# A change to a kernel

A Trainium2 kernel in raw Bass. Each change is traced through the code before it is run; then its result is given, and at the end why.

## The inputs

From the reference program:

~~~python
D_MODEL = 2048
BATCH = 1
SEQ = 256
DEPTH = 1
CONV_CH = 1024
CONV_K = 31
N_HEADS = 8
QK_NOPE = 128
QK_ROPE = 64
V_HEAD = 128
QK_HEAD = QK_NOPE + QK_ROPE
Q_LORA = 768
KV_LORA = 512
ATTN_CH = N_HEADS * V_HEAD
MIX_WIDTH = CONV_CH + ATTN_CH
IN_COLS = 2 * CONV_CH + Q_LORA + KV_LORA + QK_ROPE
ROPE_THETA = 10000.0
Q_BLOCK = 128
D_FF = ((8 * D_MODEL // 3 + 255) // 256) * 256
EPS = 1e-6
POOL_WIDTH = D_MODEL // 2
POOL_WINDOWS = (2, 4, 8, 16)
POOL_GROUP = POOL_WIDTH // len(POOL_WINDOWS)
LRU_WIDTH = D_MODEL // 2
LRU_HEADS = 8
LRU_HEAD_DIM = LRU_WIDTH // LRU_HEADS
CONV_WIDTH = 4
LRU_C = 8.0
MIX_WIDTH_2 = POOL_WIDTH + LRU_WIDTH
IN_PROJ_WIDTH = POOL_WIDTH + 2 * LRU_WIDTH
PEER_HEADS = 8
PEER_N_KEYS = 128
PEER_N_EXPERTS = PEER_N_KEYS * PEER_N_KEYS
PEER_D_KEY = 256
PEER_HALF = PEER_D_KEY // 2
PEER_TOPK = 16
PEER_CHUNK = 128
_drawn_inputs = setup_inputs
def setup_inputs(seed=0):
    out = dict(first_inputs(seed))
    for name, value in second_inputs(seed + 1).items():
        if name != "x":
            out[name + "_2"] = value
    return out
def setup_inputs(seed=0):
    import zlib
    import numpy as np
    out = dict(_drawn_inputs(seed))
    spreads = {}
    factors = {'conv_ln_b': 3.154,
     'norm1_g_2': 3.928,
     'pool_b_2': 7.617,
     'pool_scale_2': 18.987,
     'conv_b_2': 12.506,
     'gate_a_b_2': 64.0,
     'gate_x_b_2': 50.406,
     'norm2_g_2': 30.272,
     'norm_f_g_2': 7.851}
    for name, (base, spread) in spreads.items():
        noise = np.random.default_rng([zlib.crc32(name.encode()), seed]).standard_normal(out[name].shape)
        drawn = base * np.exp(spread * noise) if base else spread * noise
        out[name] = __import__('jax').numpy.asarray(drawn.astype(out[name].dtype))
    for name, factor in factors.items():
        out[name] = (out[name] * factor).astype(out[name].dtype)
    return out
~~~

## The kernel

This version passes the check below. Parts that the changes do not touch are left out, as marked.

~~~python
from contextlib import ExitStack
import numpy as np
import concourse.bass as bass
from concourse import mybir
ALU = mybir.AluOpType
ACT = mybir.ActivationFunctionType
AX = mybir.AxisListType
F32 = mybir.dt.float32
F32R = mybir.dt.float32r
I32 = mybir.dt.int32
U32 = mybir.dt.uint32
P = 128
S = 256
TT = S // P
D = 2048
DT = D // P
# ... lines 17 to 30 left out
POOL_WINDOWS = (2, 4, 8, 16)
WMAX = max(POOL_WINDOWS)
LRU_C = 8.0
LCONV = 4
PH = 8
NKEY = 128
# ... lines 37 to 44 stand in the diff
CG = 256
HCH = 16
CHUNKS = [(c, min(HCH, FT - c)) for c in range(0, FT, HCH)]
def unit_plan():
    seq = [("in1", 26, True), ("kraw", 1, False), ("uq", HEADS, False), ("ukv", HEADS // 2, False), ("out1", 16, True)]
    for j, (_, n) in enumerate(CHUNKS):
# ... lines 51 to 57 left out
        for _ in range(n):
# ... lines 59 to 66 left out
UNIT0, PIECE0, PLAIN0, FREE, LOADS = unit_plan()
NORMS = (("q", QLT), ("kv", KVT), ("ln", CT), ("conv", CT), ("attn", 8), ("post", 16),
         ("ffn", 16), ("postf", 16), ("n1", 16), ("n2", 16))
NI = {name: n for n, (name, _) in enumerate(NORMS)}
# ... lines 71 to 82 left out
def param_columns():
    at, col = {}, 0
# ... lines 85 to 89 left out
def build(nc, A, out):
    PC, NPARAM = param_columns()
    n_param_dmas = sum(len(t) for t in PARAM_TILES)
    with ExitStack() as ctx:
        def sem(name):
            return ctx.enter_context(nc.semaphore(name))
        base = -(-nc.sbuf_base // 64) * 64
        place = {}
        at = base
        for name, words in (("raw", RING * UNIT), ("whi", 4 * 1024), ("wlo", 4 * 1024), ("xhi", DT * S), ("xlo", DT * S),
                            ("res", DT * S), ("tmp", DT * S), ("mix", DT * S), ("arena", 10240), ("rest", 4736)):
            place[name] = at
            at += words * 4
        def sb(name, region, start, shape, dt=F32):
            return nc.alloc_sbuf_tensor_at(name, shape, dt, offset=place[region] + 4 * start)
        raw = sb("raw", "raw", 0, [P, RING, UNIT])
        whi = sb("whi", "whi", 0, [P, 4, KU, P], F32R)
        wlo = sb("wlo", "wlo", 0, [P, 4, KU, P], F32R)
        xhi = sb("xhi", "xhi", 0, [P, DT, S], F32R)
        xlo = sb("xlo", "xlo", 0, [P, DT, S], F32R)
        res = sb("res", "res", 0, [P, DT, S])
        tmp = sb("tmp", "tmp", 0, [P, DT, S])
        mix = sb("mix", "mix", 0, [P, DT, S])
        r_at = [0]
        def keep(name, shape, dt=F32):
            n = int(np.prod(shape[1:]))
            t = sb(name, "rest", r_at[0], shape, dt)
            r_at[0] += -(-n // 8) * 8
            assert r_at[0] <= 4736
            return t
        par = keep("par", [P, NPARAM])
        ident = keep("ident", [P, P])
        ones = keep("ones", [P, P])
        rotT = keep("rotT", [P, P])
        freq_row = keep("freq_row", [1, P])
        mask = keep("mask", [P, 3, P])
        meansq = keep("meansq", [P, S])
        invms = keep("invms", [P, S])
        rstd = keep("rstd", [P, S])
        small = keep("small", [P, 64])
# ... lines 130 to 137 stand in the diff
        sq_sum = keep("sq_sum", [P, 2, S])
        sq_r = keep("sq_r", [P, 2, 2, S])
        CPAD = CONV_K - 1
        prow = sb("prow", "tmp", 0, [P, len(PARAM_TILES), P])
        xin = sb("xin", "mix", 0, [P, TT, D])
        xn = sb("xn", "arena", 0, [P, TT, D])
        xsq = sb("xsq", "xlo", 0, [P, TT, D])
# ... lines 145 to 165 left out
        l_x = sb("l_x", "arena", 2176, [P, 8, LPAD + S])
        l_i = sb("l_i", "arena", 2176, [P, 8, S])
        l_gelu = sb("l_gelu", "arena", 4248, [P, 8, S])
        l_xc = sb("l_xc", "arena", 6296, [P, 8, S])
        win = sb("win", "arena", 8344, [P, WMAX + S])
        win2 = sb("win2", "arena", 8616, [P, WMAX + S])
        edge = sb("edge", "arena", 8888, [P, len(POOL_WINDOWS), WMAX])
# ... lines 173 to 199 stand in the diff
        pos_in = sem("pos_in")
        slot_full = [sem(f"slot_full{n}") for n in range(RING)]
        w_hi = sem("w_hi")
        w_lo = sem("w_lo")
        piece_used = sem("piece_used")
        plain_used = sem("plain_used")
# ... lines 206 to 221 left out
        norm_inv = sem("norm_inv")
# ... lines 223 to 253 left out
        zgain_in = sem("zgain_in")
        rstd_T = sem("rstd_T")
        rstd_tok = sem("rstd_tok")
# ... lines 257 to 279 left out
        tok_T = sem("tok_T")
        tok_r = sem("tok_r")
        key_T = sem("key_T")
        key_ready = sem("key_ready")
        wq_ready = sem("wq_ready")
        sc_done = sem("sc_done")
        sc_ready = sem("sc_ready")
        sel_max = sem("sel_max")
# ... lines 288 to 299 stand in the diff
        fin_out = sem("fin_out")
        stored = sem("stored")
        dve_step = sem("dve_step")
        const_step = sem("const_step")
        def landed(unit):
# ... lines 305 to 323 left out
        def in2_unit(g):
            name, first = ("in2a", 0) if g < 8 else ("in2b", 8) if g < 11 else ("in2c", 11)
# ... lines 326 to 328 left out
        def _(sp):
            for t in range(TT):
                sp.dma_start(xin[:, t, :], A["x"][0, t * P:(t + 1) * P, :]).then_inc(x_in[t], 16)
            def slot_free(unit, i=None, step=0):
# ... lines 333 to 336 left out
                if i is None:
                    sp.wait_ge(s, count)
                else:
                    sp.wait_ge(s, i * step + (count - step))
# ... lines 341 to 345 left out
            def group(unit, w, cols):
                for half in range(2):
                    slot_free(unit + half)
                    split_unit(unit + half, block_of(w, half * KU, KU, cols))
            def groups(unit, n, parts, halves_first=False):
                for m in range(4):
                    j, half = (m % 2, m // 2) if halves_first else (m // 2, m % 2)
                    w, cols, step, k0, k = parts[j]
# ... lines 354 to 384 left out
            for a in range(2):
                sp.dma_start(plain(u, DT, 2, ROPE)[:, :, a, :], block_of(A["w_in"], 0, DT, c, ROPE))\
                    .then_inc(slot_full[u % RING], 16)
            for m in range(HEADS):
# ... lines 389 to 391 left out
                for a in range(2):
                    for at, c, m in ((a * NOPE, 0, NOPE), (2 * NOPE + a * ROPE, NOPE, ROPE)):
                        src = block_of(A["w_uq"], half * QLT // 2, QLT // 2, (2 * n + a) * QK + c, m)
                        sp.dma_start(w[:, :, at:at + m], src).then_inc(slot_full[u % RING], 16)
            for n in range(HEADS // 2):
# ... lines 397 to 399 left out
                sp.dma_start(plain(u, KVT, c), block_of(A["w_ukv"], 0, KVT, n * c, c)).then_inc(slot_full[u % RING], 16)
# ... lines 401 to 410 left out
            for n, w in enumerate(("gate_a_w_2", "gate_x_w_2")):
                u = UNIT0["gates"] + n
                slot_free(u)
                sp.dma_start(plain(u, 8, P), A[w][0].rearrange("h p c -> p h c")).then_inc(slot_full[u % RING], 16)
            for n in range(8, 12):
                if n == 11:
                    u = UNIT0["pool"]
                    slot_free(u)
                    sp.dma_start(plain(u, 4, 2, 2 * P), A["pool_w_2"][0].rearrange("g (k p) c -> p g k c", p=P))\
                        .then_inc(slot_full[u % RING], 16)
                group(in2_unit(n), A["w_in_2"], IN2_COLS[n])
            groups(UNIT0["out2"], 4, [(A["w_out_2"], j * CG, 2 * CG, 0, KU) for j in range(2)])
            for n, w in enumerate(("peer_keys1_2", "peer_keys2_2")):
                u = UNIT0["keys"] + n
# ... lines 425 to 440 stand in the diff
            steps = [0]
            def link(ins):
                steps[0] += 1
                ins.then_inc(const_step, 1)
                pool.wait_ge(const_step, steps[0])
# ... lines 446 to 466 left out
            nc.gpsimd.memset(halfpi[:], float(np.pi / 2)).then_inc(const_ready, 1)
# ... lines 468 to 470 left out
            for m, name in enumerate(WIDE):
# ... lines 472 to 477 left out
                nc.gpsimd.tensor_tensor(sq_sum[:], a, b, ALU.add).then_inc(sq_added, 1)
                pool.wait_ge(sq_added, 7 * m + 1)
                with pool.Fori(1, 4) as i:
                    for j in range(2):
                        pool.wait_ge(norm_sq, i * 2 + (n + j + 1))
                        pool.sem_inc(pool_step, 1)
                        a = sq_r[:, j] if sq is None else two_tiles(sq, j, i)
                        nc.gpsimd.tensor_tensor(sq_sum[:], sq_sum[:], a, ALU.add).then_inc(sq_added, 1)
                        pool.wait_ge(sq_added, i * 2 + (7 * m + j))
                        pool.sem_inc(pool_step, 1)
                if name in POOL_LO:
                    u, n = UNIT0[POOL_LO[name]], PIECE0[POOL_LO[name]]
                    for q in range(4):
                        w = raw[:, (u + q // 2) % RING, 0:KU * CG].rearrange("p (k f c) -> p k f c", k=KU, f=2)
# ... lines 492 to 513 stand in the diff
            pe.wait_ge(const_ready, 2)
            def x_tiles(src, t, f4, bank):
                for f in range(4):
                    c = (f4 * 4 + f) * P
                    last = nc.tensor.transpose(bank[:, f * P:(f + 1) * P], src[:, t, c:c + P], ident[:])
                return last
            for n in range(8):
                t, f4 = n // 4, n % 4
# ... lines 522 to 524 left out
                x_tiles(xin, t, f4, pg[n % 3]).then_inc(x_T, 1)
# ... lines 526 to 531 left out
            for n in range(8):
                t, f4 = n // 4, n % 4
# ... lines 534 to 536 left out
                x_tiles(xn, t, f4, pl[1 + n % 3]).then_inc(xn_T, 1)
            def norm_total(n, sq):
                tiles = NORMS[n][1]
                if n:
                    pe.wait_ge(norm_inv, n)
# ... lines 542 to 546 left out
            def wide_total(name):
                n = NI[name]
                pe.wait_ge(norm_inv, n)
                pe.wait_ge(sq_added, 7 * (WIDE.index(name) + 1))
                mm(pnorm, ones[:], sq_sum[:, 0, :], start=True, stop=False)
                mm(pnorm, ones[:], sq_sum[:, 1, :], start=False, stop=True).then_inc(norm_sum, 1)
# ... lines 553 to 567 left out
            def group(piece, banks, rest=None, **k):
                half_group(piece, 0, banks, **k)
                if rest:
                    pe.wait_ge(*rest)
                half_group(piece + 2, 1, banks, **k)
            PAIRS = (pl[0:2], pl[2:4])
# ... lines 574 to 659 left out
            for hd in range(HEADS):
# ... lines 661 to 674 left out
                mm(pg[1 + hd % 2][:, P:S], v_tok[:, 1, v], probT[:, b + S:b + S + P], start=False, stop=True,
                   skip_group_check=True).then_inc(o_done, 1)
# ... lines 677 to 723 left out
            pe.sem_inc(plain_used, 2)
# ... lines 725 to 728 left out
            pe.wait_ge(slot_full[u % RING], landed(u))
# ... lines 730 to 741 left out
            pe.sem_inc(plain_used, 1)
# ... lines 743 to 749 left out
            for n in range(4):
                u = UNIT0["keys"] + n // 2
                pe.wait_ge(slot_full[u % RING], landed(u))
                if n == 3:
                    pe.wait_ge(key_ready, 1)
                for f in range(4):
                    last = nc.tensor.transpose(pg[n % 3][:, f * P:(f + 1) * P], plain(u, PH, P)[:, n % 2 * 4 + f, :], ident[:])
                last.then_inc(key_T, 1)
            pe.wait_ge(key_T, 4)
# ... lines 759 to 799 stand in the diff
            def copy(o, i):
                return nc.scalar.activation(o, i, ACT.Copy)
            def four(bank):
                return bank[:].rearrange("p (a b) -> p a b", a=4)
            def two(bank):
                return bank[:].rearrange("p (a b) -> p a b", a=2)
            def norm_squares(n, src, sq):
                tiles = NORMS[n][1]
                for t in range(0, tiles, 4):
                    e = min(t + 4, tiles)
                    activation(sq[:, t:e, :], src[:, t:e, :], ACT.Square).then_inc(norm_sq, 1)
            def norm_root(n):
                act.wait_ge(norm_inv, n + 1)
                if n:
                    act.wait_ge(norm_out, tiles_before(n))
                activation(rstd[:], invms[:], ACT.Sqrt).then_inc(norm_rstd, 1)
            def weights_hi(unit, piece, k=KU, i=None, step=0, halves=(0, 1)):
                for half in halves:
                    u = unit + half
                    act.wait_ge(slot_full[u % RING], landed(u) if i is None else i * (2 * step) + landed(u))
                    w = raw[:, u % RING, 0:k * CG].rearrange("p (k f c) -> p k f c", k=k, f=2)
                    for f in range(2):
                        n = piece + 2 * half + f
                        if n >= 4:
                            act.wait_ge(piece_used, n - 3 if i is None else i * step + (n - 3))
                        copy(whi[:, n % 4, 0:k, :], w[:, :, f, :]).then_inc(w_hi, 1)
            def input_hi(ready, gain):
                for t4 in range(0, DT, 4):
# ... lines 828 to 831 left out
                    for t in (t4, t4 + 2):
                        activation(tmp[:, t:t + 2, :], res[:, t:t + 2, :], ACT.Square).then_inc(norm_sq, 1)
            for t in range(TT):
                act.wait_ge(x_in[t], 16)
                activation(xsq[:, t, :], xin[:, t, :], ACT.Square, accum_out=x_stat[:, t:t + 1]).then_inc(x_sq, 1)
                for f4 in range(4):
                    n = 4 * t + f4
                    act.wait_ge(x_T, n + 1)
                    copy(res[:, f4 * 4:f4 * 4 + 4, t * P:(t + 1) * P], four(pg[n % 3])).then_inc(res_ready, 1)
# ... lines 841 to 866 left out
            PAIRS = (pl[0:2], pl[2:4])
# ... lines 868 to 911 left out
            def exponentials(hd):
# ... lines 913 to 917 left out
                activation(prob[:, b:b + P], score[:, b:b + P], ACT.Exp, bias=small[:, m:m + 1],
                           accum_out=small[:, m + 2:m + 3]).then_inc(exp_ready, 1)
                activation(prob[:, b + P:b + 3 * P], score[:, b + P:b + 3 * P], ACT.Exp, bias=small[:, m + 1:m + 2],
                           accum_out=small[:, m + 3:m + 4]).then_inc(exp_ready, 1)
# ... lines 922 to 950 left out
            def layer(name, turns, ready, dst, sq):
                u, n = UNIT0[name], PIECE0[name]
                def out(g, i=None):
                    done = n + 6 if g == 0 and i is None else n + 4 * (g + 1)
# ... lines 955 to 1039 left out
            for hd in range(8):
                activation(l_r[:, hd, :], l_r[:, hd, :], ACT.Exp, scale=small[:, 8 + hd:9 + hd]).then_inc(decay, 1)
# ... lines 1042 to 1049 left out
            act.wait_ge(piece_used, PIECE0["out2"])
            for t in range(0, DT, 4):
                act.wait_ge(*((pool_y, t + 4) if t < 8 else (lru_y, t - 4)))
                copy(xhi[:, t:t + 4, :], mix[:, t:t + 4, :]).then_inc(x_hi, 1)
# ... lines 1054 to 1056 left out
            def query_input(g, i=None):
                act.wait_ge(z_scaled, g + 1 if i is None else i * 2 + (g + 1))
                copy(two_tiles(zhi, g, i), two_tiles(mix, g, i)).then_inc(z_hi, 1)
                if g >= 2 or i is not None:
                    k = 7 * WIDE.index("n2") + g - 2
                    act.wait_ge(sq_added, max(k, 7 * WIDE.index("n2") + 1) if i is None else i * 2 + k)
                activation(sq_r[:, g % 2], two_tiles(res, g, i), ACT.Square).then_inc(norm_sq, 1)
# ... lines 1064 to 1073 left out
                query_input(0, i)
            weights_hi(UNIT0["wq"], PIECE0["wq"])
            query_input(7)
            for n in range(4):
                act.wait_ge(key_T, n + 1)
                copy(keysT[:, 4 * n:4 * n + 4, :], four(pg[n % 3])).then_inc(key_ready, 1)
            norm_root(NI["n2"])
# ... lines 1081 to 1114 stand in the diff
        def _(dve):
            V = nc.vector
            steps = [0]
            def link(ins):
                steps[0] += 1
                ins.then_inc(dve_step, 1)
                dve.wait_ge(dve_step, steps[0])
            def norm_inverse(n, d):
# ... lines 1123 to 1126 left out
                V.reciprocal(invms[:], meansq[:]).then_inc(norm_inv, 1)
# ... lines 1128 to 1135 left out
            def weights_lo(unit, piece, k=KU, i=None, step=0, between=None, halves=(0, 1)):
                for half in halves:
                    u = unit + half
                    w = raw[:, u % RING, 0:k * CG].rearrange("p (k f c) -> p k f c", k=k, f=2)
                    for f in range(2):
                        n = piece + 2 * half + f
                        dve.wait_ge(w_hi, n + 1 if i is None else i * step + (n + 1))
                        V.tensor_tensor(wlo[:, n % 4, 0:k, :], w[:, :, f, :], whi[:, n % 4, 0:k, :].bitcast(F32), ALU.subtract)\
                            .then_inc(w_lo, 1)
                        if between:
                            between()
# ... lines 1147 to 1158 left out
            c_ = cosT[:]
# ... lines 1160 to 1171 left out
            for n in range(8):
                t, f4 = n // 4, n % 4
# ... lines 1174 to 1307 left out
            for c, (t0, n) in enumerate(CHUNKS):
                u, pc = UNIT0[f"gu{c}"], PIECE0[f"gu{c}"]
                def scale_gates(i=None):
                    k = pairs + 1
                    done = pc + 6 if i is None and c == 0 else pc + 4
# ... lines 1313 to 1350 left out
                def down_out(g, i=None):
                    dve.wait_ge(piece_used, pd + 4 * (g + 1) if i is None else i * 8 + (pd + 4 * (g + 1)))
                    for f in range(2):
                        t = 2 * g + f
                        d = tmp[:, t, :] if i is None else tmp[:, bass.ds(i * 4 + t, 1), :].rearrange("p a b -> p (a b)")
                        bank = pl[2 * (g % 2) + f][:, 0:S]
# ... lines 1357 to 1420 left out
            def pool_group(g):
                w = POOL_WINDOWS[g]
                dve.wait_ge(in2_ready, 2 + 4 + g + 1)
                for f in (2 * g, 2 * g + 1):
                    cur, other, spare, step = p_u[:, f, :], win[:], win2[:], 1
                    while step < w:
                        link(V.tensor_tensor(other[:, step:], cur[:, step:], cur[:, 0:WMAX + S - step], ALU.add))
                        cur, other, spare, step = other, spare, other, 2 * step
# ... lines 1429 to 1475 left out
            def out2_out(g, i=None):
# ... lines 1477 to 1482 left out
                dve.wait_ge(out2_ready, 2 + g + 1 if i is None else i * 2 + (2 + g + 1))
# ... lines 1484 to 1487 left out
            def query_input(g, i=None):
                dve.wait_ge(z_hi, g + 1 if i is None else i * 2 + (g + 1))
# ... lines 1490 to 1505 left out
            def wide(ap, axis, shape):
                return ap.unsqueeze(axis).broadcast_to(shape)
            def best(sets):
                for s, rest, v, ix in sets:
                    last = V.max(v[:, 0:8], s)
                link(last)
                for s, rest, v, ix in sets:
                    V.max_index(ix[:, 0:8], v[:, 0:8], s)
                    last = V.match_replace(rest, v[:, 0:8], s, NEG)
                link(last)
                for s, rest, v, ix in sets:
                    last = V.max(v[:, 8:16], rest)
                link(last)
# ... lines 1519 to 1616 stand in the diff
                dve.sem_inc(fin_inv, 1)
# ... lines 1618 to 1625 stand in the diff
        'conv_b_2', 'gate_a_w_2', 'gate_a_b_2', 'gate_x_w_2', 'gate_x_b_2', 'lru_lambda_2', 'w_out_2', 'norm2_g_2',
        'peer_wq_2', 'peer_keys1_2', 'peer_keys2_2', 'peer_u_2', 'peer_v_2', 'norm_f_g_2']
def kernel(**inputs):
    import concourse.bacc as bacc
    from concourse.bass_utils import run_bass_kernel_spmd
# ... lines 1631 to 1640 left out
~~~

## The check

Each version is built for the chip and then run in the instruction-level simulator with its race detector on. The run must end, and the outputs must be finite and agree with the reference within bounds. A version can fail by a data race, a semaphore race, a deadlock, NaN or inf, wrong values, a read of memory that it has not written, or a refusal by the build. The simulator fills memory that was never written with NaN and refuses most reads of bytes that still belong to an earlier tile.

## Change 1, to the kernel above

~~~diff
--- before.py
+++ after.py
@@ -37,8 +37,31 @@
 TOPK = 16
 HSLOTS = TT * TOPK
 SLOTS = PH * HSLOTS
-GR = 4
 NEG = -3.0e38
+HROWS = PH * TOPK
+def row_order():
+    order = [("u", 0, n, k) for n in range(PH) for k in range(TOPK)]
+    for n in range(PH):
+        for k in range(TOPK):
+            order += [("u", 1, n, k), ("v", 0, n, k)]
+    return order + [("v", 1, n, k) for n in range(PH) for k in range(TOPK)]
+ROW_ORDER = row_order()
+ROW_AT = {what: j for j, what in enumerate(ROW_ORDER)}
+ROWS_FIRST = 5
+ROWS_ALL = 17
+ROWS_GROW = 80
+def row_buffers():
+    before, uses, plan = {}, {}, []
+    ring = list(range(ROWS_FIRST))
+    for j in range(len(ROW_ORDER)):
+        if j == ROWS_GROW:
+            ring = list(range(ROWS_FIRST, ROWS_ALL)) + ring[j % ROWS_FIRST:] + ring[:j % ROWS_FIRST]
+        b = ring[j % ROWS_FIRST if j < ROWS_GROW else (j - ROWS_GROW) % ROWS_ALL]
+        uses[b] = uses.get(b, 0) + 1
+        plan.append((b, uses[b], before.get(b, 0)))
+        before[b] = j + 1
+    return plan
+ROW_PLAN = row_buffers()
 RING = 4
 UNIT = 2048
 KU = 8
@@ -130,8 +153,6 @@
         x_stat = keep("x_stat", [P, 6])
         halfpi = keep("halfpi", [P, 1])
         iota16 = keep("iota16", [P, TOPK])
-        idx_r = keep("idx_r", [P, GR], I32)
-        w_r = keep("w_r", [P, HSLOTS])
         gate = keep("gate", [P, SLOTS])
         expert = keep("expert", [P, SLOTS], I32)
         dots = keep("dots", [P, SLOTS])
@@ -173,27 +194,33 @@
         p_d = tmp[:, 0:8, :]
         l_m = tmp[:, 8:16, :]
         l_r = mix[:, 8:16, :]
-        zc = sb("zc", "arena", 0, [P, TT, D])
-        acc = sb("acc", "arena", TT * D, [P, TT, D])
-        keysT = sb("keysT", "arena", 2 * TT * D, [P, 2 * PH, NKEY])
+        acc = sb("acc", "arena", 0, [P, TT, D])
+        keysT = sb("keysT", "arena", TT * D, [P, 2 * PH, NKEY])
+        gain_d = sb("gain_d", "arena", TT * D + 2 * PH * NKEY, [P, D])
         zhi = sb("zhi", "tmp", 0, [P, DT, S], F32R)
         zlo = sb("zlo", "mix", 0, [P, DT, S], F32R)
-        row = [sb(f"row{n}", ("res", "xlo")[n // 2], n % 2 * D, [P, D]) for n in range(GR)]
-        qh = sb("qh", "xhi", 0, [P, 2, 2, S])
-        sc = sb("sc", "xhi", 1024, [P, 2, 4, NKEY])
-        work = sb("work", "xhi", 2048, [P, 4, NKEY])
-        cand = sb("cand", "xhi", 2560, [P, TT, TOPK * TOPK])
-        cand2 = sb("cand2", "xhi", 3072, [P, TT, TOPK * TOPK])
-        top_v = sb("top_v", "xhi", 3584, [P, 4, TOPK])
-        top_i = sb("top_i", "xhi", 3648, [P, 4, TOPK], U32)
-        top_f = sb("top_f", "xhi", 3712, [P, 4, TOPK])
-        ctop = sb("ctop", "xhi", 3776, [P, TT, TOPK])
-        cpos = sb("cpos", "xhi", 3808, [P, TT, TOPK], U32)
-        cposi = sb("cposi", "xhi", 3840, [P, 2, TT, TOPK], I32)
-        cposf = sb("cposf", "xhi", 3904, [P, 2, TT, TOPK])
-        gain_f = sb("gain_f", "raw", 0, [P, D])
-        pl = [ctx.enter_context(nc.psum_tensor(f"pl{n}", [P, 512], F32)) for n in range(4)]
-        pg = [ctx.enter_context(nc.psum_tensor(f"pg{n}", [P, 512], F32)) for n in range(4)]
+        homes = [("xlo", 0), ("xlo", D), ("arena", 10240 - D), ("res", 0), ("res", D)]
+        homes += [("raw", n * UNIT) for n in range(RING)]
+        homes += [(region, n * D) for region in ("whi", "wlo", "tmp", "mix") for n in range(2)]
+        row = [sb(f"row{n}", region, start, [P, D]) for n, (region, start) in enumerate(homes)]
+        qh = sq_r
+        sc0 = sb("sc0", "xhi", 0, [P, 2, 2, NKEY])
+        sc1 = sb("sc1", "xhi", 512, [P, PH, 2, NKEY])
+        work = sb("work", "xhi", 2560, [P, 2, NKEY])
+        cand = sb("cand", "xhi", 2816, [P, TOPK * TOPK])
+        cand2 = sb("cand2", "xhi", 3072, [P, TOPK * TOPK])
+        top_v = sb("top_v", "xhi", 3328, [P, 2, TOPK])
+        top_i = sb("top_i", "xhi", 3360, [P, 2, TOPK], U32)
+        top_f = sb("top_f", "xhi", 3392, [P, 2, TOPK])
+        ctop = sb("ctop", "xhi", 3424, [P, TOPK])
+        cpos = sb("cpos", "xhi", 3440, [P, TOPK], U32)
+        cposi = sb("cposi", "xhi", 3456, [P, 2, TOPK], I32)
+        cposf = sb("cposf", "xhi", 3488, [P, 2, TOPK])
+        pl_all = ctx.enter_context(nc.psum_tensor("pl", [P, 2048], F32))
+        pg_all = ctx.enter_context(nc.psum_tensor("pg", [P, 2048], F32))
+        pl = [pl_all[:, n * 512:(n + 1) * 512] for n in range(4)]
+        pg = [pg_all[:, n * 512:(n + 1) * 512] for n in range(4)]
+        z_at = (pg_all, pl_all)
         pnorm = pg[3][:, 0:S]
         x_in = [sem(f"x_in{t}") for t in range(TT)]
         par_in = sem("par_in")
@@ -288,12 +315,14 @@
         sel_exp = sem("sel_exp")
         sel_ready = sem("sel_ready")
         gain_in = sem("gain_in")
-        idx_copied = sem("idx_copied")
         pool_step = sem("pool_step")
-        row_full = [sem(f"row_full{n}") for n in range(GR)]
+        row_full = [sem(f"row_full{n}") for n in range(ROWS_ALL)]
         row_used = sem("row_used")
         act_ready = sem("act_ready")
-        w_copied = sem("w_copied")
+        weight_ready = sem("weight_ready")
+        sc1_ready = sem("sc1_ready")
+        z_ready = sem("z_ready")
+        acc_step = [sem(f"acc_step{t}") for t in range(TT)]
         fin_sq = sem("fin_sq")
         fin_inv = sem("fin_inv")
         fin_rstd = sem("fin_rstd")
@@ -425,16 +454,15 @@
                 slot_free(u)
                 sp.dma_start(plain(u, PH, P), A[w][0].rearrange("h p c -> p h c")).then_inc(slot_full[u % RING], 16)
             sp.wait_ge(lru_y, 8)
-            for t in range(TT):
-                sp.dma_start(zc[:, t, :], A["norm2_g_2"].broadcast_to([P, D])).then_inc(zgain_in, 16)
+            sp.dma_start(gain_d[:], A["norm2_g_2"].broadcast_to([P, D])).then_inc(zgain_in, 16)
             groups(UNIT0["wq"], 4, [(A["peer_wq_2"], j * CG, 2 * CG, 0, KU) for j in range(2)])
-            sp.wait_ge(w_lo, FREE[-1][1])
-            sp.dma_start(gain_f[:], A["norm_f_g_2"].rearrange("(a n) -> a n", a=1).broadcast_to([P, D])).then_inc(gain_in, 16)
+            sp.wait_ge(z_ready, TT)
+            sp.dma_start(gain_d[:], A["norm_f_g_2"].rearrange("(a n) -> a n", a=1).broadcast_to([P, D])).then_inc(gain_in, 16)
             for t in range(TT):
                 for half in range(2):
                     c = slice(half * D // 2, (half + 1) * D // 2)
                     sp.wait_ge(fin_out, 2 * t + half + 1)
-                    sp.dma_start(out[0, t * P:(t + 1) * P, c], zc[:, t, c]).then_inc(stored, 16)
+                    sp.dma_start(out[0, t * P:(t + 1) * P, c], acc[:, t, c]).then_inc(stored, 16)
             sp.wait_ge(stored, 2 * 16 * TT)
         @block.gpsimd
         def _(pool):
@@ -492,22 +520,20 @@
                         pool.wait_ge(w_hi, n + q + 1)
                         nc.gpsimd.tensor_tensor(wlo[:, (n + q) % 4], w[:, :, q % 2, :], whi[:, (n + q) % 4].bitcast(F32),
                                                 ALU.subtract).then_inc(w_lo, 1)
-            for n, table in enumerate(("peer_u_2", "peer_v_2")):
-                with pool.Fori(0, PH) as hd:
-                    for j in range(HSLOTS):
-                        done = n * SLOTS + j
-                        if n == 0 and j % TOPK == 0:
-                            pool.wait_ge(sel_ready, hd * TT + (j // TOPK + 1))
-                            pool.sem_inc(pool_step, 1)
-                        pool.wait_ge(row_used, hd * HSLOTS + (done + 1))
-                        pool.sem_inc(pool_step, 1)
-                        nc.gpsimd.tensor_copy(idx_r[:, j % GR:j % GR + 1], expert[:, bass.ds(hd * HSLOTS + j, 1)])\
-                            .then_inc(idx_copied, 1)
-                        pool.wait_ge(idx_copied, hd * HSLOTS + (done + 1))
-                        pool.sem_inc(pool_step, 1)
-                        nc.gpsimd.indirect_dma_start(row[j % GR][:], None, A[table][0],
-                                                     bass.IndirectOffsetOnAxis(ap=idx_r[:, j % GR:j % GR + 1], axis=0))\
-                            .then_inc(row_full[j % GR], 16)
+            for j, (table, t, n, k) in enumerate(ROW_ORDER):
+                b, _, used = ROW_PLAN[j]
+                if table == "u" and k == 0:
+                    pool.wait_ge(sel_ready, t * PH + n + 1)
+                if j == 3:
+                    pool.wait_ge(tok_r, 8)
+                if j == ROWS_GROW:
+                    pool.wait_ge(sc1_ready, PH)
+                if used:
+                    pool.wait_ge(row_used, used)
+                at = t * HROWS + n * TOPK + k
+                nc.gpsimd.indirect_dma_start(row[b][:], None, A["peer_u_2" if table == "u" else "peer_v_2"][0],
+                                             bass.IndirectOffsetOnAxis(ap=expert[:, at:at + 1], axis=0))\
+                    .then_inc(row_full[b], 16)
         @block.tensor
         def _(pe):
             mm = nc.tensor.matmul
@@ -759,41 +785,59 @@
             pe.sem_inc(plain_used, 2)
             wide_total("n2")
             pe.wait_ge(z_lo, 8)
-            def peer_scores(j, i=None):
-                pe.wait_ge(wq_ready, j + 3 if i is None else i * 2 + (j + 3))
-                if i is not None:
-                    pe.wait_ge(sc_ready, i * 2 + (j - 1))
+            def queries(n):
+                bank, first = pl[n % 2], PIECE0["wq"] + 4 * n
+                pe.wait_ge(wq_ready, n + 1)
+                for half in range(2):
+                    for f in range(2):
+                        m = first + 2 * half + f
+                        q = bank[:, f * S:(f + 1) * S]
+                        pe.wait_ge(w_hi, m + 1)
+                        for t in range(KU):
+                            x = half * KU + t
+                            mm(q, whi[:, m % 4, t, :], zhi[:, x, :], start=(half == 0 and f == 0 and t == 0), stop=False,
+                               skip_group_check=True)
+                            mm(q, whi[:, m % 4, t, :], zlo[:, x, :], start=False, stop=False, skip_group_check=True)
+                        pe.wait_ge(w_lo, m + 1)
+                        for t in range(KU):
+                            last = mm(q, wlo[:, m % 4, t, :], zhi[:, half * KU + t, :], start=False,
+                                      stop=(half == 1 and t == KU - 1), skip_group_check=True)
+                        last.then_inc(piece_used, 1)
+            def peer_scores(n):
+                pe.wait_ge(wq_ready, n + 3)
+                if n >= 2:
+                    pe.wait_ge(sc1_ready, n - 1)
                 for m in range(4):
                     t, half = m // 2, m % 2
-                    n = half * PH + j
-                    keys = keysT[:, n, :] if i is None else keysT[:, bass.ds(i * 2 + n, 1), :].rearrange("p a b -> p (a b)")
-                    last = mm(pg[j][:, m * P:(m + 1) * P], qh[:, j, half, t * P:(t + 1) * P], keys, start=True, stop=True)
+                    last = mm(pl[2 + n % 2][:, m * P:(m + 1) * P], qh[:, n % 2, half, t * P:(t + 1) * P], keysT[:, half * PH + n, :],
+                              start=True, stop=True)
                 last.then_inc(sc_done, 1)
-            pe.wait_ge(wq_ready, 1)
-            group(PIECE0["wq"], PAIRS[0], xh=zhi, xl=zlo)
+            queries(0)
             pe.wait_ge(key_ready, 4)
             peer_scores(0)
             for t in range(TT):
-                last = nc.tensor.transpose(pl[2][:, t * P:(t + 1) * P], rstd[:, t * P:(t + 1) * P], ident[:])
+                last = nc.tensor.transpose(pl[3][:, t * P:(t + 1) * P], rstd[:, t * P:(t + 1) * P], ident[:])
             last.then_inc(rstd_T, 1)
+            pe.wait_ge(norm_inv, NI["n2"] + 1)
             for m in range(8):
                 t, f4 = m // 4, m % 4
-                if m >= 2:
+                if m == 4:
+                    pe.wait_ge(rstd_tok, 1)
+                elif m == 5:
+                    pe.wait_ge(sc1_ready, 1)
+                elif m >= 6:
                     pe.wait_ge(tok_r, m - 1)
+                bank = pg[f4] if t == 0 else pl[3 - m % 2]
                 for f in range(4):
-                    last = nc.tensor.transpose(pg[1 + m % 2][:, f * P:(f + 1) * P],
+                    last = nc.tensor.transpose(bank[:, f * P:(f + 1) * P],
                                                res[:, f4 * 4 + f, t * P:(t + 1) * P], ident[:])
                 last.then_inc(tok_T, 1)
-            pe.wait_ge(rstd_tok, 1)
-            pe.wait_ge(wq_ready, 2)
-            group(PIECE0["wq"] + 4, PAIRS[1], xh=zhi, xl=zlo)
+            queries(1)
             pe.wait_ge(tok_r, 8)
             peer_scores(1)
-            with pe.Fori(1, PH // 2) as i:
-                for j in range(2):
-                    pe.wait_ge(wq_ready, i * 2 + (j + 1))
-                    group(PIECE0["wq"] + 4 * j, PAIRS[j], xh=zhi, xl=zlo, i=i, step=8)
-                    peer_scores(j, i)
+            for n in range(2, PH):
+                queries(n)
+                peer_scores(n)
         @block.scalar
         def _(act):
             activation = nc.scalar.activation
@@ -1081,34 +1125,47 @@
             def score_copy(n):
                 act.wait_ge(sc_done, n + 1)
                 if n >= 2:
-                    act.wait_ge(sel_max, TT * (n - 1))
-                copy(sc[:, n % 2], four(pg[n % 2])).then_inc(sc_ready, 1)
-            def gate_exp(n):
-                act.wait_ge(sel_max, TT * (n + 1))
-                g = gate[:, n * HSLOTS:(n + 1) * HSLOTS]
+                    act.wait_ge(sel_max, n - 1)
+                bank = four(pl[2 + n % 2])
+                copy(sc0[:, n % 2], bank[:, 0:2]).then_inc(sc_ready, 1)
+                copy(sc1[:, n], bank[:, 2:4]).then_inc(sc1_ready, 1)
+            def gate_exp(t, n):
+                act.wait_ge(sel_max, t * PH + n + 1)
+                at = t * HROWS + n * TOPK
+                g = gate[:, at:at + TOPK]
                 activation(g, g, ACT.Exp).then_inc(sel_exp, 1)
+            def gelu_dots(t, half):
+                act.wait_ge(row_used, ROW_AT["u", t, half * 4 + 3, TOPK - 1] + 1)
+                at = t * HROWS + half * 4 * TOPK
+                d = dots[:, at:at + 4 * TOPK]
+                activation(d, d, ACT.Gelu_apprx_tanh).then_inc(act_ready, 1)
             weights_hi(UNIT0["wq"] + 2, PIECE0["wq"] + 4)
             score_copy(0)
             act.wait_ge(rstd_T, 1)
-            copy(small[:, 56:56 + TT], pl[2][:, 0:TT * P].rearrange("p (t c) -> p t c", t=TT)[:, :, 0]).then_inc(rstd_tok, 1)
-            for n in range(8):
-                act.wait_ge(tok_T, n + 1)
-                t, f4 = n // 4, n % 4
-                copy(acc[:, t, f4 * 512:(f4 + 1) * 512], pg[1 + n % 2][:]).then_inc(tok_r, 1)
+            copy(small[:, 56:56 + TT], pl[3][:, 0:TT * P].rearrange("p (t c) -> p t c", t=TT)[:, :, 0]).then_inc(rstd_tok, 1)
+            for m in range(8):
+                act.wait_ge(tok_T, m + 1)
+                t, f4 = m // 4, m % 4
+                copy(acc[:, t, f4 * 512:(f4 + 1) * 512], pg[f4] if t == 0 else pl[3 - m % 2]).then_inc(tok_r, 1)
             for n in range(1, PH + 2):
                 if n + 1 < PH:
                     weights_hi(UNIT0["wq"] + 2 * (n + 1), PIECE0["wq"] + 4 * (n + 1))
                 if n < PH:
                     score_copy(n)
-                if n >= 2:
-                    gate_exp(n - 2)
-            for n in range(PH):
-                act.wait_ge(row_used, GR + (n + 1) * HSLOTS)
-                d = dots[:, n * HSLOTS:(n + 1) * HSLOTS]
-                activation(d, d, ACT.Gelu_apprx_tanh).then_inc(act_ready, 1)
+                if 2 <= n:
+                    gate_exp(0, n - 2)
+                if n == 7:
+                    gelu_dots(0, 0)
+            gate_exp(1, 0)
+            gelu_dots(0, 1)
+            for n in range(1, PH):
+                gate_exp(1, n)
+                if n == 5:
+                    gelu_dots(1, 0)
+            gelu_dots(1, 1)
             for t in range(TT):
-                act.wait_ge(row_used, GR + 2 * SLOTS - (TT - 1 - t) * TOPK)
-                activation(zc[:, t, :], acc[:, t, :], ACT.Square, accum_out=small[:, 32 + t:33 + t]).then_inc(fin_sq, 1)
+                act.wait_ge(row_used, ROW_AT["v", t, PH - 1, TOPK - 1] + 1)
+                activation(acc[:, t, :], z_at[t][:], ACT.Square, accum_out=small[:, 32 + t:33 + t]).then_inc(fin_sq, 1)
                 act.wait_ge(fin_inv, t + 1)
                 activation(small[:, 36 + t:37 + t], small[:, 34 + t:35 + t], ACT.Sqrt).then_inc(fin_rstd, 1)
         @block.vector
@@ -1519,98 +1576,77 @@
                 for s, rest, v, ix in sets:
                     last = V.max_index(ix[:, 8:16], v[:, 8:16], rest)
                 link(last)
-            def best_keys(n, t):
-                dve.wait_ge(sc_ready, n + 1)
-                best([(sc[:, n % 2, m, :], work[:, m, :], top_v[:, m, :], top_i[:, m, :]) for m in (2 * t, 2 * t + 1)])
-                V.tensor_copy(top_f[:, 2 * t:2 * t + 2, :], top_i[:, 2 * t:2 * t + 2, :])
-                link(V.tensor_tensor(cand[:, t, :].rearrange("p (a b) -> p a b", a=TOPK),
-                                     wide(top_v[:, 2 * t, :], 2, [P, TOPK, TOPK]),
-                                     wide(top_v[:, 2 * t + 1, :], 1, [P, TOPK, TOPK]), ALU.add))
-            def choose(n, t):
-                best([(cand[:, t, :], cand2[:, t, :], ctop[:, t, :], cpos[:, t, :])])
-                ci = cpos[:, t, :].bitcast(I32)
-                V.tensor_scalar(cposi[:, 0, t, :], ci, 4, None, ALU.logical_shift_right)
-                link(V.tensor_scalar(cposi[:, 1, t, :], ci, 15, None, ALU.bitwise_and))
-                at = n * HSLOTS + t * TOPK
-                V.tensor_tensor(gate[:, at:at + TOPK], ctop[:, t, :], ctop[:, t, 0:1].broadcast_to([P, TOPK]), ALU.subtract)\
+            def best_keys(t, n):
+                dve.wait_ge(sc_ready if t == 0 else sc1_ready, n + 1)
+                sc = sc0[:, n % 2] if t == 0 else sc1[:, n]
+                best([(sc[:, m, :], work[:, m, :], top_v[:, m, :], top_i[:, m, :]) for m in range(2)])
+                V.tensor_copy(top_f[:], top_i[:])
+                link(V.tensor_tensor(cand[:].rearrange("p (a b) -> p a b", a=TOPK),
+                                     wide(top_v[:, 0, :], 2, [P, TOPK, TOPK]),
+                                     wide(top_v[:, 1, :], 1, [P, TOPK, TOPK]), ALU.add))
+            def choose(t, n):
+                best([(cand[:], cand2[:], ctop[:], cpos[:])])
+                ci = cpos[:].bitcast(I32)
+                V.tensor_scalar(cposi[:, 0, :], ci, 4, None, ALU.logical_shift_right)
+                link(V.tensor_scalar(cposi[:, 1, :], ci, 15, None, ALU.bitwise_and))
+                at = t * HROWS + n * TOPK
+                V.tensor_tensor(gate[:, at:at + TOPK], ctop[:], ctop[:, 0:1].broadcast_to([P, TOPK]), ALU.subtract)\
                     .then_inc(sel_max, 1)
-                link(V.tensor_copy(cposf[:, :, t, :], cposi[:, :, t, :]))
+                link(V.tensor_copy(cposf[:], cposi[:]))
                 full = [P, TOPK, TOPK]
                 j16 = iota16[:].unsqueeze(1).broadcast_to(full)
-                picks = [c_[:, t, :].rearrange("p (k j) -> p k j", k=TOPK) for c_ in (cand, cand2)]
+                picks = [c_[:].rearrange("p (k j) -> p k j", k=TOPK) for c_ in (cand, cand2)]
                 for half in range(2):
-                    last = V.tensor_tensor(picks[half], wide(cposf[:, half, t, :], 2, full), j16, ALU.is_equal)
+                    last = V.tensor_tensor(picks[half], wide(cposf[:, half, :], 2, full), j16, ALU.is_equal)
                 link(last)
                 for half in range(2):
-                    last = V.tensor_tensor(picks[half], picks[half], wide(top_f[:, 2 * t + half, :], 1, full), ALU.mult)
+                    last = V.tensor_tensor(picks[half], picks[half], wide(top_f[:, half, :], 1, full), ALU.mult)
                 link(last)
                 for half in range(2):
-                    last = V.tensor_reduce(cposf[:, half, t, :], picks[half], AX.X, ALU.add)
+                    last = V.tensor_reduce(cposf[:, half, :], picks[half], AX.X, ALU.add)
                 link(last)
-                V.scalar_tensor_tensor(expert[:, at:at + TOPK], cposf[:, 0, t, :], float(NKEY), cposf[:, 1, t, :],
+                V.scalar_tensor_tensor(expert[:, at:at + TOPK], cposf[:, 0, :], float(NKEY), cposf[:, 1, :],
                                        ALU.mult, ALU.add).then_inc(sel_ready, 1)
-                dve.wait_ge(sel_ready, n * TT + t + 1)
-            def products(n, t, part):
-                first = n * HSLOTS + t * TOPK + part * TOPK // 2
-                for j in range(first, first + TOPK // 2):
-                    dve.wait_ge(row_full[j % GR], 16 * (j // GR + 1))
-                    r = row[j % GR][:]
-                    V.tensor_tensor_reduce(r, r, zc[:, t, :], 1.0, 0.0, ALU.mult, ALU.add, dots[:, j:j + 1]).then_inc(row_used, 1)
+                dve.wait_ge(sel_ready, t * PH + n + 1)
+            def product(t, n, k):
+                j = ROW_AT["u", t, n, k]
+                b, use, _ = ROW_PLAN[j]
+                at = t * HROWS + n * TOPK + k
+                dve.wait_ge(row_full[b], 16 * use)
+                V.tensor_tensor_reduce(row[b][:], row[b][:], z_at[t][:], 1.0, 0.0, ALU.mult, ALU.add, dots[:, at:at + 1])\
+                    .then_inc(row_used, 1)
+            def accumulate(t, n, k):
+                j = ROW_AT["v", t, n, k]
+                b, use, _ = ROW_PLAN[j]
+                at = t * HROWS + n * TOPK + k
+                dve.wait_ge(row_full[b], 16 * use)
+                first = n == 0 and k == 0
+                if first:
+                    dve.wait_ge(row_used, ROW_AT["u", t, PH - 1, TOPK - 1] + 1)
+                else:
+                    dve.wait_ge(row_used, j if t else j - 1)
+                V.scalar_tensor_tensor(z_at[t][:], row[b][:], dots[:, at:at + 1], acc[:, t, :] if first else z_at[t][:],
+                                       ALU.mult, ALU.add).then_inc(row_used, 1)
             def queries(n):
                 dve.wait_ge(piece_used, PIECE0["wq"] + 4 * (n + 1))
                 if n >= 2:
                     dve.wait_ge(sc_done, n - 1)
                 for half in range(2):
-                    last = V.tensor_tensor(qh[:, n % 2, half, :], pl[2 * (n % 2) + half][:, 0:S], rstd[:], ALU.mult)
+                    last = V.tensor_tensor(qh[:, n % 2, half, :], pl[n % 2][:, half * S:(half + 1) * S], rstd[:], ALU.mult)
                 last.then_inc(wq_ready, 1)
-            weights_lo(UNIT0["wq"] + 2, PIECE0["wq"] + 4)
-            queries(0)
-            best_keys(0, 0)
-            choose(0, 0)
-            dve.wait_ge(tok_r, 8)
-            dve.sem_inc(row_used, GR)
-            best_keys(0, 1)
-            choose(0, 1)
-            def input_tokens(t):
-                dve.wait_ge(rstd_tok, 1)
-                dve.wait_ge(zgain_in, 16 * TT)
-                link(V.scalar_tensor_tensor(zc[:, t, :], acc[:, t, :], small[:, 56 + t:57 + t], zc[:, t, :], ALU.mult, ALU.mult))
-            input_tokens(0)
-            for n in range(PH):
-                for t in range(TT):
-                    products(n, t, 0)
-                    if t == 0 and n == 0:
-                        queries(1)
-                        input_tokens(1)
-                    if n + 1 < PH:
-                        best_keys(n + 1, t)
-                    products(n, t, 1)
-                    if n + 1 < PH:
-                        choose(n + 1, t)
-                    m = n + 3 if n else t + 2
-                    if m < PH:
-                        weights_lo(UNIT0["wq"] + 2 * m, PIECE0["wq"] + 4 * m, halves=(t,) if n else (0, 1))
-                if n + 2 < PH:
-                    queries(n + 2)
-                if n == PH - 2:
-                    dve.wait_ge(sel_exp, PH)
-                    g3 = gate[:].rearrange("p (s k) -> p s k", k=TOPK)
-                    link(V.tensor_reduce(small[:, 0:PH * TT], g3, AX.X, ALU.add))
-                    link(V.reciprocal(small[:, 0:PH * TT], small[:, 0:PH * TT]))
-                    link(V.tensor_tensor(g3, g3, wide(small[:, 0:PH * TT], 2, [P, PH * TT, TOPK]), ALU.mult))
-            dve.wait_ge(act_ready, PH)
-            link(V.tensor_tensor(dots[:], gate[:], dots[:], ALU.mult))
-            with dve.Fori(0, PH) as n:
-                V.tensor_copy(w_r[:], dots[:, bass.ds(n * HSLOTS, HSLOTS)]).then_inc(w_copied, 1)
-                dve.wait_ge(w_copied, n + 1)
-                for j in range(HSLOTS):
-                    t = j // TOPK
-                    dve.wait_ge(row_full[j % GR], n * (16 * HSLOTS // GR) + 16 * (SLOTS // GR + j // GR + 1))
-                    V.scalar_tensor_tensor(acc[:, t, :], row[j % GR][:], w_r[:, j:j + 1], acc[:, t, :], ALU.mult, ALU.add)\
-                        .then_inc(row_used, 1)
-                    dve.wait_ge(row_used, n * HSLOTS + (GR + SLOTS + j + 1))
-            dve.wait_ge(gain_in, 16)
-            for t in range(TT):
+            def row_weights(t, half):
+                first = t * HROWS + half * 4 * TOPK
+                s4 = small[:, 8 * half:8 * half + 4]
+                g3 = gate[:, first:first + 4 * TOPK].rearrange("p (s k) -> p s k", k=TOPK)
+                dve.wait_ge(sel_exp, t * PH + half * 4 + 4)
+                link(V.tensor_reduce(s4, g3, AX.X, ALU.add))
+                link(V.reciprocal(s4, s4))
+                link(V.tensor_tensor(g3, g3, wide(s4, 2, [P, 4, TOPK]), ALU.mult))
+                dve.wait_ge(act_ready, 2 * t + half + 1)
+                w = slice(first, first + 4 * TOPK)
+                link(V.tensor_tensor(dots[:, w], gate[:, w], dots[:, w], ALU.mult))
+            def final(t):
+                dve.wait_ge(gain_in, 16)
                 dve.wait_ge(fin_sq, t + 1)
                 link(V.tensor_scalar(small[:, 34 + t:35 + t], small[:, 32 + t:33 + t], 1.0 / D, EPS, ALU.mult, ALU.add))
                 link(V.reciprocal(small[:, 34 + t:35 + t], small[:, 34 + t:35 + t]))
@@ -1618,8 +1654,64 @@
                 dve.wait_ge(fin_rstd, t + 1)
                 for half in range(2):
                     c = slice(half * D // 2, (half + 1) * D // 2)
-                    V.scalar_tensor_tensor(zc[:, t, c], acc[:, t, c], small[:, 36 + t:37 + t], gain_f[:, c], ALU.mult, ALU.mult)\
+                    V.scalar_tensor_tensor(acc[:, t, c], z_at[t][:, c], small[:, 36 + t:37 + t], gain_d[:, c], ALU.mult, ALU.mult)\
                         .then_inc(fin_out, 1)
+            weights_lo(UNIT0["wq"] + 2, PIECE0["wq"] + 4)
+            queries(0)
+            best_keys(0, 0)
+            choose(0, 0)
+            dve.wait_ge(rstd_tok, 1)
+            dve.wait_ge(zgain_in, 16)
+            dve.wait_ge(tok_r, 4)
+            V.scalar_tensor_tensor(pg_all[:], pg_all[:], small[:, 56:57], gain_d[:], ALU.mult, ALU.mult).then_inc(z_ready, 1)
+            dve.wait_ge(z_ready, 1)
+            queries(1)
+            for n in range(PH):
+                for k in range(0, 4):
+                    product(0, n, k)
+                if n + 1 < PH:
+                    best_keys(0, n + 1)
+                else:
+                    best_keys(1, 0)
+                for k in range(4, 8):
+                    product(0, n, k)
+                if n + 1 < PH:
+                    choose(0, n + 1)
+                else:
+                    choose(1, 0)
+                for k in range(8, 12):
+                    product(0, n, k)
+                if n + 2 < PH:
+                    weights_lo(UNIT0["wq"] + 2 * (n + 2), PIECE0["wq"] + 4 * (n + 2))
+                for k in range(12, 16):
+                    product(0, n, k)
+                if n + 2 < PH:
+                    queries(n + 2)
+                if n == 5:
+                    row_weights(0, 0)
+            dve.wait_ge(sc1_ready, PH)
+            dve.wait_ge(tok_r, 8)
+            V.scalar_tensor_tensor(pl_all[:], acc[:, 1, :], small[:, 57:58], gain_d[:], ALU.mult, ALU.mult).then_inc(z_ready, 1)
+            dve.wait_ge(z_ready, 2)
+            for n in range(PH):
+                for k in range(TOPK):
+                    product(1, n, k)
+                    accumulate(0, n, k)
+                    if n + 1 < PH and k == 3:
+                        best_keys(1, n + 1)
+                    if n + 1 < PH and k == 7:
+                        choose(1, n + 1)
+                    if n == 0 and k == 7:
+                        row_weights(0, 1)
+                    if n == 5 and k == 15:
+                        row_weights(1, 0)
+            row_weights(1, 1)
+            for n in range(PH):
+                for k in range(TOPK):
+                    accumulate(1, n, k)
+                    if n == 0 and k == 7:
+                        final(0)
+            final(1)
 _INS = ['x', 'positions', 'pre_mix_norm', 'w_in', 'q_norm', 'w_uq', 'kv_norm', 'w_ukv', 'conv_w', 'conv_b', 'conv_ln_g',
         'conv_ln_b', 'conv_out_norm', 'attn_out_norm', 'w_out', 'post_mix_norm', 'pre_ffn_norm', 'w_gate', 'w_up',
         'w_down', 'post_ffn_norm', 'norm1_g_2', 'w_in_2', 'pool_w_2', 'pool_b_2', 'pool_scale_2', 'conv_w_2',
~~~

### Trace

1. The diff, hunk by hunk.
 - Constants: GR goes; ROW_ORDER (512 rows), ROW_PLAN, ROWS_FIRST 5, ROWS_ALL 17 and ROWS_GROW 80 arrive.
 - keep(): `idx_r` and `w_r` go.
 - Layout: `zc` goes; `acc`, `keysT`, `gain_d`, 17 row homes, `qh = sq_r`, `sc0`, `sc1` and smaller top-k scratch are placed; `pl_all` and `pg_all` are four banks each.
 - Semaphores: 17 `row_full`, plus `weight_ready`, `sc1_ready`, `z_ready` and `acc_step`.
 - SP: gains load into `gain_d`; outputs store from `acc`.
 - Pool: unrolled indirect loads, with waits at j == 3 and j == 80.
 - PE: unrolled `queries` and `peer_scores`, one query bank each.
 - ACT: score copies, exponentials and gelu by token tile.
 - DVE: products, accumulates in PSUM, weights and final.

2. Space. In `arena`, `acc` is 0..4096, `keysT` 4096..6144, `gain_d` 6144..8192 and row2 8192..10240: exactly 10240 words. Rows 0 and 1 fill `xlo`, rows 3 and 4 `res`, rows 5 to 8 `raw`, and rows 9 to 16 `whi`, `wlo`, `tmp` and `mix`, two each. In `xhi`, `sc1` is 512..2560 (8*2*128 = 2048), `work` 2560..2816, `cand` 2816..3072 and the last scratch ends at 3520, below 4096. No overlap.

3. Is `gain_d` loaded over live LRU data (`l_xc`, 6296..8344)? SP waits `lru_y` 8 first, which is all eight LRU tiles. The second gain load waits `z_ready` TT, after both readers of the first gain. `final` waits `gain_in`, 16. Closed.

4. Does `qh = sq_r` clobber squares Pool still adds? DVE's `queries(0)` waits for `piece_used`, which PE raises only after `wide_total("n2")`, and that waits `sq_added` to `7 * (index + 1)`. Closed.

5. One query bank holds two column groups, f = 0 and f = 1. Only half 0, f 0, t 0 has start=True. The Trainium skill (PSUM page) says this clears the written bits of the whole bank, so f = 1, columns 256..511, overwrites on its first write and then adds. Later matmuls in either half have start=False. The values come out right. Bank reuse: PE `queries(2)` waits `wq_ready` 3, DVE's `queries(0)`, given the base of two that `n + 3` in `peer_scores` implies.

6. Token transposes. t = 0 goes to pg[0..3]; `key_ready` 4 frees the key banks and `norm_inv` frees pnorm. m = 4 uses pl[3] after `rstd_tok`; m = 5 uses pl[2] after `sc1_ready` 1; m = 6 and 7 wait `tok_r` 5 and 6, the copies of m = 4 and 5. `peer_scores(1)` into pl[3] waits `tok_r` 8. Ordered.

7. The z product reads and writes `pg_all` after `tok_r` 4, with one PSUM tensor input, which VectorE may take. The second writes `pl_all` after `sc1_ready` 8 and `tok_r` 8, when all score banks have been read. Each is followed by a `z_ready` wait. Legal and ordered.

8. Row reuse below the growth point. j = 0..4 take buffers 0..4; j = 5 takes buffer 0 with used = 1 and waits `row_used` 1; j = 79 takes buffer 4 and waits 75. DVE consumes in ROW_ORDER: u0, then u1 and v0 interleaved, then v1. The counts match. j = 3 waits `tok_r` 8 before `res` is overwritten. `tok_r` 8 needs ACT's eight copies, PE's m = 4 to 7 and `sc1_ready` 1, none of which needs row 3. Closed.

9. Growth at j = 80. The code is `if j == ROWS_GROW: pool.wait_ge(sc1_ready, PH)`. Row j = 80 is ("u", 0, 5, 0), since 5*16 + 0 = 80. The plan gives it buffer 5, raw slot 0, first use. Memory safety holds: `sc1_ready` 8 follows the last query matmuls, so `raw`, `whi`, `wlo`, `tmp` and `mix` are all free.

10. Can `sc1_ready` reach 8 without row 80? Its only increment is in `score_copy(n)`, once for each n from 0 to 7. The eighth waits `sc_done` 8, from PE `peer_scores(7)`. That call stands after PE `queries(7)`, which executes `pe.wait_ge(w_lo, m + 1)` for pieces PIECE0["wq"] + 28 to 31.

11. Who supplies those `w_lo` pieces? DVE: `if n + 2 < PH: weights_lo(UNIT0["wq"] + 2 * (n + 2), ...)`. For n + 2 = 7 this is iteration n = 5, placed after `for k in range(8, 12): product(0, n, k)`. In addition `peer_scores(7)` waits `wq_ready` 10, raised by DVE `queries(7)` at the end of that same iteration.

12. DVE by hand. n = 0: products j = 0..15, weights_lo for 2, queries(2). n = 3: products j = 48..63, weights and queries for 5. n = 4: products j = 64..79, choose(0, 5), weights and queries for 6. n = 5 begins with `product(0, 5, 0)`, whose `dve.wait_ge(row_full[b], 16 * use)` has b = 5 and use = 1. Only Pool's DMA for j = 80 raises row_full[5] the first time.

13. Could another party break this? Pool is stopped in program order before that DMA, and `sel_ready` 6 is already met, so the stop is `sc1_ready`. `POOL_LO` might let Pool make some low pieces, but its printed loop covers q 0..3 of a name's first pieces and finishes before the row loop; the DVE code explicitly makes those of query 7. ACT can finish `score_copy(6)` (`sel_max` 5, `sc_done` 7), leaving `sc1_ready` at 7. PE then sits in `queries(7)` awaiting `w_lo`. The cycle stands: Pool awaits ACT, ACT awaits PE, PE awaits DVE, DVE awaits Pool.

14. Remaining places, briefly. After each tile's first, `accumulate` for t = 0 waits `row_used` j - 1, the count after the previous accumulate at index j - 2; for t = 1 it waits j. `gelu_dots(0, 0)` waits row 63's use plus one, 64, reached before the stall. Tail code is never entered. The semaphore total cannot be formed from printed lines, though growth is about a dozen.

15. Forecast: no earlier race or illegal operand was found. The four-engine cycle at row 80 does not depend on timing, because every edge is program order or a count that only one engine can still raise. The run should stop with `sc1_ready` at 7 and DVE waiting for row_full[5].

Verdict before the run: it deadlocks (chance of passing: 3 in 100).

### Result

The version deadlocked.

~~~text
DeadlockException: Deadlock detected!
simulate(): machine quiescent with 52 timeline(s) still parked — deadlock:
  core 0 I-10152: parked on SemWait { wait: SyncWait { sync_type: semaphore, id: 191, ant_name: Some("sc_done"), wait_mode: sem_ge_imm, wait_value: Some(8), wait_reg: None }, receive_overhead_ns: 4 }
  core 0 I-13008: parked on SemWait { wait: SyncWait { sync_type: semaphore, id: 203, ant_name: Some("row_full5"), wait_mode: sem_ge_imm, wait_value: Some(16), wait_reg: None }, receive_overhead_ns: 7 }
  core 0 I-1399: parked on SemWait { wait: SyncWait { sync_type: semaphore, id: 218, ant_name: Some("sc1_ready"), wait_mode: sem_ge_imm, wait_value: Some(8), wait_reg: None }, receive_overhead_ns: 8 }
[cut]
~~~

## Trying a fix

Step 13's cycle is confirmed: one engine waits for `sc1_ready` 8 (Pool's growth wait), one for `row_full5` 16 (DVE's row 80), one for `sc_done` 8 (ACT's last score copy). Growth must follow row 95, the last product before DVE's `queries(7)`.

~~~diff
--- before.py
+++ after.py
@@ -50,5 +50,5 @@
 ROWS_FIRST = 5
 ROWS_ALL = 17
-ROWS_GROW = 80
+ROWS_GROW = 96
 def row_buffers():
     before, uses, plan = {}, {}, []
~~~

Rows 80 to 95 now use the first five buffers, so DVE reaches `queries(7)` and PE and ACT can bring `sc1_ready` to 8 before row 96 is needed. `row_buffers` recomputes every count; the rotated ring starts its old buffers at 1, last used by row 91. No space is added. The remaining risk is the half of the program that the stall hid: PSUM accumulation, the row weights and the final stores, where the printed counts appear consistent. Chance of passing: 77 in 100.

The patched version passed the check.

The run confirms that growth at row 96 breaks the cycle and that the tail passes too, on the simulator only, as the patched version was not run on a chip. The patch cures the fault and gives up the 12 added buffers for rows 80 to 95. "Growth must follow row 95" holds only for the present DVE order: issuing the last `weights_lo` and `queries` earlier is another place to mend.

## Why change 1 failed

The rule comes from the code: each queue runs in program order, so a wait may stand only where everything that raises its count can run without what the queue issues later.

Before the change, Pool's row loop waited for `sel_ready`, `row_used` and its own `idx_copied`. The four row buffers lay in `res` and `xlo`, so the place of a buffer made no row load wait for the end of the queries; the loads of a late head waited only for that head's own selection and for the earlier uses of the buffers.

A chip would hang too: the Trainium skill's page on debugging hangs lists unsatisfiable semaphore waits as a cause.

The trace in hindsight. The forecast was right, by the real cause. Steps 9 to 13 decided it.

Step 14 is false in "growth is about a dozen". The added semaphores are 13 `row_full`, `weight_ready`, `sc1_ready`, `z_ready` and two `acc_step`, 18 in all; `idx_copied` and `w_copied` go, so the net growth is 16.

Step 13 set aside `POOL_LO`, whose table is left out, on the explicit DVE call. Step 5 inferred the base of two in `wq_ready`. The failing run never reached the tail; the patched version ran through it and passed.

To carry over. When a prefetch queue gains a wait for all of a later stage's work, find the last instruction that this stage needs from the consumer and check that it stands before the first consumption of the gated prefetch. Check the score copies' own waits in the same way.
